# A change to a kernel

A Trainium2 kernel in raw Bass. Each change is traced through the code before it is run; then its result is given, and at the end why.

## The inputs

From the reference program:

~~~python
D_MODEL = 1024
BATCH = 1
SEQ = 512
DEPTH = 1
N_META = 16
BLOCK_Q = 128
A_HEADS = 8
A_HEAD_DIM = 64
A_WIDTH = A_HEADS * A_HEAD_DIM
IDX_HEADS = 8
IDX_DIM = 64
TOPK_MAX = 256
B_HEADS = 8
B_NOPE = 64
B_ROPE = 32
B_V = 64
B_WIDTH = B_HEADS * B_V
Q_LORA = 256
KV_LORA = 128
ROPE_THETA = 10000.0
REL_BUCKETS = 32
REL_MAX_DIST = 128
D_MIX = A_WIDTH + B_WIDTH
IN_SPLITS = (
    A_WIDTH,
    A_WIDTH,
    A_WIDTH,
    A_WIDTH,
    IDX_HEADS * IDX_DIM,
    IDX_DIM,
    IDX_HEADS,
    Q_LORA,
    KV_LORA,
    B_ROPE,
    B_WIDTH,
)
D_IN = sum(IN_SPLITS)
IN_OFFSETS = tuple(int(v) for v in np.cumsum(IN_SPLITS)[:-1])
ALPHA = (2.0 * DEPTH) ** 0.25
BETA = (8.0 * DEPTH) ** -0.25
LN_EPS = 1e-5
RMS_EPS = 1e-6
NEG = float(np.finfo(np.float32).min)
kernel_name = "hymba_dsa_mla_deepnorm"
_drawn_inputs = setup_inputs
def setup_inputs(seed: int = 0) -> dict:
    key = jax.random.key(seed)
    ks = jax.random.split(key, 16)
    f32 = jnp.float32
    nrm = lambda k, shape: jax.random.normal(k, shape, dtype=f32)
    return {
        "x": nrm(ks[0], (BATCH, SEQ, D_MODEL)),
        "meta_tokens": nrm(ks[1], (N_META, D_MODEL)),
        "ln_emb_g": 1.0 + 0.02 * nrm(ks[2], (D_MODEL,)),
        "ln_emb_b": 0.02 * nrm(ks[3], (D_MODEL,)),
        "w_in": nrm(ks[4], (DEPTH, D_MODEL, D_IN)) * D_MODEL ** -0.5,
        "w_uq": nrm(ks[5], (DEPTH, Q_LORA, B_HEADS * (B_NOPE + B_ROPE))) * Q_LORA ** -0.5,
        "q_norm_g": 1.0 + 0.02 * nrm(ks[6], (DEPTH, Q_LORA)),
        "w_ukv": nrm(ks[7], (DEPTH, KV_LORA, B_HEADS * (B_NOPE + B_V))) * KV_LORA ** -0.5,
        "kv_norm_g": 1.0 + 0.02 * nrm(ks[8], (DEPTH, KV_LORA)),
        "rel_bias": 0.2 * nrm(ks[9], (REL_BUCKETS, A_HEADS)),
        "w_out": nrm(ks[10], (DEPTH, D_MIX, D_MODEL)) * (D_MIX ** -0.5) * BETA,
        "ln_post_g": 1.0 + 0.02 * nrm(ks[11], (DEPTH, D_MODEL)),
        "ln_post_b": 0.02 * nrm(ks[12], (DEPTH, D_MODEL)),
    }
def setup_inputs(seed=0):
    import zlib
    import numpy as np
    out = dict(_drawn_inputs(seed))
    spreads = {}
    factors = {'ln_emb_g': 2.732,
     'ln_emb_b': 2.824,
     'q_norm_g': 8.0,
     'kv_norm_g': 8.0,
     'rel_bias': 8.0,
     'ln_post_g': 2.829,
     'ln_post_b': 2.887}
    for name, (base, spread) in spreads.items():
        noise = np.random.default_rng([zlib.crc32(name.encode()), seed]).standard_normal(out[name].shape)
        drawn = base * np.exp(spread * noise) if base else spread * noise
        out[name] = __import__('jax').numpy.asarray(drawn.astype(out[name].dtype))
    for name, factor in factors.items():
        out[name] = (out[name] * factor).astype(out[name].dtype)
    return out
~~~

## The kernel

This version passes the check below. Parts that the changes do not touch are left out, as marked.

~~~python
import math
from contextlib import ExitStack
import concourse.bass as bass
import concourse.mybir as mybir
import numpy as np
F32 = mybir.dt.float32
F32R = mybir.dt.float32r
BF16 = mybir.dt.bfloat16
ALU = mybir.AluOpType
ACT = mybir.ActivationFunctionType
AX_X = mybir.AxisListType.X
P = 128
D = 1024
DC = D // P
META = 16
NQ = 512
T = META + NQ
QT = NQ // P
TILES = [(4, META), (0, P), (1, P), (2, P), (3, P)]
HEADS = 8
HD = 64
PAIRS = HEADS // 2
ROPE = 32
QL = 256
KVL = 128
TOPK = 128
PICKED = TOPK - META
ROUNDS = PICKED // 8
SWAP = [*range(16, 32), *range(16)]
BUCKETS = 32
ALPHA = 2.0 ** 0.25
LN_EPS = 1e-5
RMS_EPS = 1e-6
SCALE_A = HD ** -0.5
SCALE_B = (HD + ROPE) ** -0.5
SCALE_W = HEADS ** -0.5
MASKED = float(2.0 ** 100)
FUTURE = -1e38
TAKEN = -3.4e38
QA, KA, VA, GA, QI, KI, WI, CQ, CKV, KPE, GB = 0, 512, 1024, 1536, 2048, 2560, 2624, 2632, 2888, 3016, 3048
CHUNKS = [(128 * j, min(128, T - 128 * j)) for j in range(5)]
NK = [META + 128 * (i + 1) for i in range(QT)]
POFF = [0, 144, 416, 816]
PW = 1344
SOFF = [800, 0, 1024, 272]
UNITS = [[3, 1, 0], [2]]
CO = [0, 512, 912, 1184, 1328]
IOFF = [896, 1024, 512, 0]
IW = 1280
VECW = 656
RING = 4
RAW = 3
BLOCKS = [("cq", 0), ("cq", 1), ("ckv", 0), ("kk", 0), ("qi", 0), ("qi", 1), ("gate", 0), ("gate", 1), ("qi", 2),
# ... lines 54 to 58 left out
EXTRA = [("out", 4), ("out", 5)]
NB = {b: n for n, b in enumerate(BLOCKS)}
UPQ = [(("uv", 0), 4), (("uqk", 2), 0), (("uqk", 2), 2), (("uqk", 2), 4)]
UPK = [(("uv", 0), 6), (("uv", 0), 7), (("uqk", 2), 6), (("uqk", 2), 7)]
SLOT, PREV = [], []
# ... lines 64 to 73 left out
LOW_BY_DVE = [b in (("out", 0), ("out", 2), ("out", 4)) for b in BLOCKS]
HIGH_BY_DVE = [b in (("cq", 0), ("cq", 1)) for b in BLOCKS]
def last_reader(b):
    kind, n = BLOCKS[b]
    return {"ckv": ("ckv", 0, 1), "kk": ("kk", 0, 1),
            "uqpe": ("qpe", 1, 0), "uv": ("kn", 1, 1), "uqk": ("kn", 3, 1), "va": ("va", n // 2, 4),
            "ka": ("ka", n, 1), "out": ("out", n, 3)}.get(kind, (kind, n, 0))
def schedule():
    order, loaded = [], [0]
    def need(block, extra=0):
        while loaded[0] < len(BLOCKS) and (loaded[0] <= NB[block] or extra):
            prev = PREV[loaded[0]]
            if (prev is not None and ("J",) + last_reader(prev) not in order
                    or BLOCKS[loaded[0]] in EXTRA and ("S", 2 * HEADS - 1) not in order):
                assert loaded[0] > NB[block], (block, BLOCKS[prev])
                break
            extra -= loaded[0] > NB[block]
            order.append(("W", loaded[0]))
            loaded[0] += 1
    def job(kind, n=0, m=0, extra=1):
        block = {"cq": ("cq", 1), "ckv": ("ckv", 0), "kk": ("kk", 0), "qpe": ("uqpe", 0), "uv": ("uv", 0),
                 "qn": UPQ[n % PAIRS][0], "kn": UPK[n % PAIRS][0], "va": ("va", 2 * n + 1)}.get(kind, (kind, n))
        need(block)
        order.append(("J", kind, n, m))
        need(block, extra)
# ... lines 99 to 118 left out
    def pick(count):
        for _ in range(min(count, len(halves))):
            order.append(("TOPK", *halves.pop(0)))
# ... lines 122 to 155 left out
    for g in range(2 * HEADS):
# ... lines 157 to 162 left out
            if g == HEADS - 1:
                jobs = [("qa", 0), ("ka", 0, 0), ("ka", 0, 1)]
        elif more:
            jobs = [("ka", p + 1, 0), ("ka", p + 1, 1)] if g % 2 else [("qa", p + 1)]
        else:
            jobs = [("out", *outs.pop(0)) for _ in range(6 if g % 2 == 0 else 4)]
        pair = (g - 3) // 2 if g >= 3 and g % 2 else None
        late = pair is not None and g >= HEADS - 1 and more or g == HEADS - 1
        order.append(("S", g))
        if g > HEADS and g % 2 and more:
            job(*jobs.pop(0), extra=0)
        order.append(("X", g))
        if g < HEADS:
            pick(1)
        if jobs[0][0] == "qn":
            order.append(("QPE", jobs[0][1]))
            job(*jobs.pop(0), extra=0)
            order[-2:] = order[:-3:-1]
        if pair is not None and not late:
            order += [("PV", pair, 0), ("PV", pair, 1)]
        if g >= HEADS and not more:
            for _ in range(3 if g % 2 == 0 else 2):
                job(*jobs.pop(0))
        order.append(("R", g))
        if HEADS <= g < 2 * HEADS - 2:
            order.append(("FOLD", g - HEADS + 2))
        if g < HEADS and g % 2 == 0:
            pick(1 if g == 0 else 2)
        if g == HEADS - 1:
            assert not halves
            order += [("MASK",), ("BIAS",), ("FOLD", 0), ("FOLD", 1)]
        for n, j in enumerate(jobs):
            if late and n == len(jobs) - 1:
                order.append(("PV", pair, 0))
# ... lines 197 to 220 left out
        job("out", 6, t)
        if t == QT - 1:
            order.append(("LNQ",))
        job("out", 7, t)
        order += [("LNB", t), ("LNC", t)]
    return order
ORDER = schedule()
JOBS = [s[1:] for s in ORDER if s[0] == "J"]
NJ = {j: n for n, j in enumerate(JOBS)}
EMPTY = {"cq": (1, 0), "ckv": (1, 0), "kk": (4, 2), "qi": (1, 1), "gate": (1, 0), "qpe": (0, 2), "uv": (1, 0),
         "qn": (1, 1), "kn": (1, 1), "va": (1, 0), "qa": (2, 2), "ka": (4, 4), "out": (0, 1), "tq": (2, 0)}
BY_ACT, BY_DVE = [0], [0]
for _j in JOBS:
    BY_ACT.append(BY_ACT[-1] + EMPTY[_j[0]][0])
    BY_DVE.append(BY_DVE[-1] + EMPTY[_j[0]][1])
BLOCK_OF = {"cq": lambda n, m: [("cq", 0), ("cq", 1)], "ckv": lambda n, m: [("ckv", 0)],
            "kk": lambda n, m: [("kk", 0)], "qpe": lambda n, m: [("uqpe", 0)], "uv": lambda n, m: [("uv", 0)],
            "qn": lambda n, m: [UPQ[n][0]], "kn": lambda n, m: [UPK[n][0]],
            "va": lambda n, m: [("va", 2 * n), ("va", 2 * n + 1)]}
MIXED = [s[1] for s in ORDER if s[0] == "MIX"]
LAST_JOB = [NJ[last_reader(_b)] for _b in range(len(BLOCKS))]
LAST_IN_JOB = max(n for n, j in enumerate(JOBS) if j[0] not in ("out", "tq"))
TOPK_HALF = [(3,), (0, 1, 2)]
def build(nc, x, meta, ln_emb_g, ln_emb_b, rel_bias, ln_post_g, ln_post_b, weights, gains, onehot, cos_t,
          sin_t, out):
    vec_dram = nc.dram_tensor("bias_vector", (HEADS, VECW), F32, kind="Internal").ap()
    bias_dram = nc.dram_tensor("bias_by_distance", (HEADS, P, VECW), F32, kind="Internal").ap()
    ctx = ExitStack()
    with ctx:
        def sb(name, shape, dt=F32, into=None):
            return (into or ctx).enter_context(nc.sbuf_tensor(name, shape, dt))
        def sem(name):
            return ctx.enter_context(nc.semaphore(name))
        res = sb("res", [P, QT, D])
# ... lines 255 to 278 left out
        mv = sb("mv", [P, 5, 2])
        rstd = sb("rstd", [P, 5])
# ... lines 281 to 319 left out
        post_g, post_b = pr[:, 0, 0:D], pr[:, 1, 0:D]
        oh_sb = iw[0:BUCKETS, 0:VECW]
        vec_sb = mix[0:HEADS, 0:2, :].rearrange("p a n -> p (a n)")[:, 0:VECW]
        ps_s = ctx.enter_context(nc.psum_tensor("ps_s", [P, 1536], F32))
        ps_t = ctx.enter_context(nc.psum_tensor("ps_t", [P, 1024], F32))
        ps_o = ctx.enter_context(nc.psum_tensor("ps_o", [P, 512], F32))
        ps_j = ctx.enter_context(nc.psum_tensor("ps_j", [P, 2, 512], F32))
# ... lines 327 to 336 left out
        post_in = sem("post_in")
# ... lines 338 to 346 left out
        stats = sem("stats")
        root = sem("root")
        xn_done = sem("xn_done")
# ... lines 350 to 354 left out
        shift = sem("shift")
        ln_pool = sem("ln_pool")
        y_pool = sem("y_pool")
# ... lines 358 to 361 left out
        job_mm = sem("job_mm")
        job_act = sem("job_act")
        job_dve = sem("job_dve")
# ... lines 365 to 383 left out
        t_act = sem("t_act")
        t_dve = sem("t_dve")
        o_mm = sem("o_mm")
        o_mix = sem("o_mix")
        mix_h = sem("mix_h")
        mix_l = sem("mix_l")
        ln_s = sem("ln_s")
        y_done = sem("y_done")
        bn_s = sem("bn_s")
        eps = sem("eps")
        kp = sem("kp")
        squared = sem("squared")
        rope_m = sem("rope_m")
        def hbank(c):
            return (ps_s[:, 512:1024], ps_o[:, :], ps_t[:, 512:1024], ps_s[:, 1024:1536])[c % 4]
        def ibank(h, u):
            w = (512, 512, 256)[u]
            if h % 2 == 0:
                return ps_s[:, 512 * u:512 * u + w]
            return ps_o[:, 0:w] if u == 2 else ps_t[:, 512 * u:512 * u + w]
        def vec_bank(n):
            return (ps_s[0:HEADS, 0:512], ps_t[0:HEADS, P:P + VECW - 512])[n]
        def mixed(low_, c):
            if c < 4:
                return (hl if low_ else hh)[:, c, 0:NQ]
            return (mbl if low_ else mbh)[:, c - 4, :]
        def cells(buf, b):
            kind = BLOCKS[b][0]
            rows = 4 if kind == "uqpe" else DC
            cols = {"kk": HD + ROPE + HEADS}.get(kind, P)
            return buf[:, 0:rows, 0:cols]
        def raw_of(b):
            return cells(raw[:, b % RAW, :, :], b)
        def ring_of(high, b):
            buf, slot = (wh if high else wl), SLOT[b]
            if slot >= RING:
                buf, slot = (wxh if high else wxl), slot - RING
            return cells(buf[:, :, slot * P:slot * P + P], b)
        def low_made(eng, b):
            eng.wait_ge(w_low, max(LOW_BY_DVE[:b + 1].count(False), 2))
            if any(LOW_BY_DVE[:b + 1]):
                eng.wait_ge(w_low_dve, LOW_BY_DVE[:b + 1].count(True))
        def slot_free(eng, b):
            if PREV[b] is not None:
                eng.wait_ge(job_mm, LAST_JOB[PREV[b]] + 1)
            if SLOT[b] >= RING:
                eng.wait_ge(s_min, 8 * HEADS)
        def high_made(eng, b):
            if HIGH_BY_DVE[b]:
                eng.wait_ge(w_high_dve, HIGH_BY_DVE[:b + 1].count(True))
            else:
                eng.wait_ge(w_high, HIGH_BY_DVE[:b + 1].count(False))
        def low_part(eng, b, done):
            high_made(eng, b)
            slot_free(eng, b)
            eng.tensor_tensor(ring_of(False, b), raw_of(b), ring_of(True, b).bitcast(F32),
                              ALU.subtract).then_inc(done, 1)
        def high_part(act, b):
            act.wait_ge(raw_in[b % RAW], 16 * (b // RAW + 1))
            slot_free(act, b)
            act.activation(ring_of(True, b), raw_of(b), ACT.Copy).then_inc(w_high, 1)
        def q_free(act, kind, n):
            if kind == "qi" and n >= 2:
                act.wait_ge(i_mm, 3 * (n - 1))
            if kind == "qa":
                act.wait_ge(i_mm, 3 * PAIRS)
                if n >= 2:
                    act.wait_ge(s_mm, 2 * (HEADS + 2 * n - 2))
        def k_free(act, n):
            if n:
                act.wait_ge(s_mm, 2 * (HEADS + 2 * n))
            else:
                act.wait_ge(s_mm, 2 * HEADS)
                act.wait_ge(job_mm, NJ["kn", PAIRS - 1, 1] + 1)
                act.wait_ge(rope_t, 2)
                act.wait_ge(low_dve, 3)
                act.wait_ge(kp, 5)
                act.wait_ge(qpe_in, 32 * PAIRS)
# ... lines 462 to 492 left out
        def _(pool):
# ... lines 494 to 507 left out
            for stage, *arg in ORDER:
                if stage == "W":
                    if arg[0] == 0:
                        pool.wait_ge(w_high_dve, 2)
                        for n in range(0, DC, DC // 2):
                            c = slice(n, n + DC // 2)
                            pool.tensor_tensor(wl[:, c, 0:2 * P].rearrange("p c (b n) -> p b c n", b=2), raw[:, 0:2, c, :],
                                               wh[:, c, 0:2 * P].rearrange("p c (b n) -> p b c n", b=2).bitcast(F32),
                                               ALU.subtract).then_inc(w_low, 1)
                    elif arg[0] > 1 and not LOW_BY_DVE[arg[0]]:
                        low_part(pool, arg[0], w_low)
                elif stage == "RES":
# ... lines 520 to 522 left out
                    if arg[0] % 2 == 0:
                        pool.tensor_tensor(res[:, t, :], res[:, t, :], emb_g, ALU.mult).then_inc(res_done, 1)
                    else:
                        pool.wait_ge(res_done, 2 * t + 1)
                        pool.tensor_tensor(res[:, t, :], res[:, t, :], emb_b, ALU.add).then_inc(res_done, 1)
                elif stage == "KPE":
                    k0, k1 = k_b[HD:HD + ROPE, 0, :], k_b[HD:HD + ROPE, 1, :]
# ... lines 530 to 532 left out
                    pool.wait_ge(tab_in, 32)
                    pool.tensor_tensor(k1, k1, cos_sb[HD:HD + ROPE, :], ALU.mult).then_inc(kp, 1)
                    pool.tensor_tensor(k0, k0, sin_sb[HD:HD + ROPE, :], ALU.mult).then_inc(kp, 1)
                    pool.wait_ge(kp, 3)
                    pool.tensor_tensor(k0, k0, k1, ALU.add).then_inc(kp, 1)
                    pool.wait_ge(kp, 4)
                    pool.tensor_copy(k1, k0).then_inc(kp, 1)
# ... lines 540 to 545 left out
                elif stage == "R":
                    g = arg[0]
                    k = g % 2
                    for n, i in enumerate(UNITS[0] + UNITS[1]):
                        a = pr[:, k, POFF[i]:POFF[i] + NK[i]]
                        if n in (0, 3):
                            pool.wait_ge(r_done, 2 * g + (1 if n == 0 else 2))
                        pool.tensor_scalar(a, a, rden[:, k, n:n + 1], 1.0, ALU.mult, ALU.mult).then_inc(scaled, 1)
                elif stage == "FOLD":
                    h = arg[0]
                    pool.wait_ge(bias_in[h], 16)
                    if h == 0:
                        pool.wait_ge(masked, QT + 1)
                    if h >= 2:
                        pool.wait_ge(s_min, 4 * (HEADS + h - 1))
                    for i in range(QT):
                        s = slice(POFF[i], POFF[i] + NK[i])
                        pool.tensor_tensor(bm[:, h % 2, s], bias[:, h % 4, T - NK[i]:T], mask[:, s],
                                           ALU.add).then_inc(folded, 1)
                elif stage == "LNC" and arg[0] < QT - 1:
                    t = arg[0]
                    y = res[:, t, :]
                    pool.wait_ge(post_in, 32)
                    pool.wait_ge(xn_done, 5 + t + 1)
                    pool.tensor_tensor(y, y, post_g, ALU.mult).then_inc(ln_pool, 1)
                    pool.wait_ge(ln_pool, t + 1)
                    pool.tensor_tensor(y, y, post_b, ALU.add).then_inc(y_pool, 1)
        @block.scalar
        def _(act):
            def spread_bias(h):
                src = bass.AP(bias_dram.tensor, h * P * VECW, [[VECW - 1, P], [1, T]])
                if h >= 4:
                    act.wait_ge(folded, QT * (h - 3))
                act.dma_start(bias[:, h % 4, :], src).then_inc(bias_in[h], 16)
            for n in range(6):
                if n < 5:
                    t, r = TILES[n]
                    act.wait_ge(stats, n + 1)
                    act.activation(rstd[0:r, t:t + 1], mv[0:r, t, 1:2], ACT.Sqrt, bias=eps_ln[0:r, 0:1]).then_inc(root, 1)
                if n:
                    t, r = TILES[n - 1]
                    src = x_meta if t == 4 else res[:, t, :]
                    act.wait_ge(shift, 2 * n)
                    act.activation(src[0:r, :], src[0:r, :], ACT.Identity, bias=nmr[0:r, t:t + 1],
                                   scale=rstd[0:r, t:t + 1]).then_inc(xn_done, 1)
            act.wait_ge(par_in, 32)
            for c in range(DC):
                if c % 2:
                    act.wait_ge(x_t, c + 2)
                    act.activation(hbank(c), hbank(c), ACT.Identity, bias=bcol[:, c:c + 1],
                                   scale=gcol[:, c:c + 1]).then_inc(h_aff_act, 1)
                    act.wait_ge(h_aff_act, c // 2 + 1)
                else:
                    act.wait_ge(h_aff, c // 2 + 1)
                act.activation(hh[:, c, META:T], hbank(c), ACT.Copy).then_inc(h_high, 1)
                if c == 3:
                    high_part(act, 2)
            for stage, *arg in ORDER:
                if stage == "W":
                    if arg[0] >= 3:
                        high_part(act, arg[0])
                elif stage == "J":
                    kind, n, m = arg
                    j = NJ[kind, n, m]
                    bank = ps_j[:, j % 2, :]
                    if EMPTY[kind][0]:
                        act.wait_ge(job_mm, j + 1)
                    if kind == "cq":
                        act.activation(cq_t[:, n, :], bank, ACT.Copy).then_inc(job_act, 1)
                    elif kind == "ckv":
                        act.activation(ckv_t[:, 264 * m:264 * m + 264], bank[:, 0:264], ACT.Copy).then_inc(job_act, 1)
                    elif kind == "kk":
                        for v in range(2):
                            act.activation(ki[HD * v:HD * v + HD, 0, 264 * m:264 * m + 264], bank[0:HD, 0:264],
# ... lines 620 to 625 left out
                    elif kind == "qi":
                        q_free(act, kind, n)
                        act.activation(qs[:, n % 2, 0, :], bank, ACT.Copy, scale=SCALE_A).then_inc(job_act, 1)
                    elif kind == "qa":
                        q_free(act, kind, n)
                        for e in range(2):
                            act.activation(qs[0:HD, n % 2, e, :], bank[HD * e:HD * e + HD, :], ACT.Copy,
                                           scale=-SCALE_A).then_inc(job_act, 1)
                    elif kind == "gate":
                        if n == 0:
# ... lines 636 to 640 left out
                    elif kind == "qn":
                        if n:
                            act.wait_ge(s_mm, 4 * n)
                        act.activation(q_b[0:HD, 0, :], bank[0:HD, :], ACT.Copy, scale=-SCALE_B).then_inc(job_act, 1)
                    elif kind == "kn":
                        if n:
# ... lines 647 to 696 left out
                elif stage == "SS":
                    act.wait_ge(ss_mm, 2)
                    for m in range(2):
                        act.activation(rkv[:, 264 * m:264 * m + 264], ps_s[:, 512 + 512 * m:776 + 512 * m], ACT.Sqrt,
                                       bias=eps_rms[:, 0:1], scale=1.0 / KVL).then_inc(root, 1)
                elif stage == "CAST" and arg[0] == 0:
                    for c in range(2):
# ... lines 704 to 708 left out
                elif stage == "WI":
                    act.wait_ge(wi_mm, 1)
                    act.activation(wi[:, :, :], ps_o[:, 0:QT * HEADS].rearrange("p (t h) -> p t h", t=QT),
                                   ACT.Copy, scale=SCALE_W).then_inc(wi_cp, 1)
                elif stage == "I":
                    h = arg[0]
# ... lines 715 to 720 left out
                elif stage == "X":
                    g = arg[0]
                    k = g % 2
                    for n, i in enumerate(UNITS[0] + UNITS[1]):
                        act.wait_ge(s_min, 4 * g + (3 if n < 3 else 4))
                        if n == 0 and 2 <= g <= HEADS:
                            act.wait_ge(job_mm, NJ["tq", g - 2, 0] + 1)
                        if n == 0 and g >= 2:
                            act.wait_ge(r_done, 2 * (g - 1))
# ... lines 730 to 737 left out
                elif stage == "TP":
# ... lines 739 to 741 left out
                    if g >= 2:
                        act.wait_ge(o_mm, g // 2)
                    act.activation(pt[:, k, 0:512], ps_t[:, 0:512], ACT.Copy).then_inc(t_act, 1)
                elif stage == "MIX":
                    c = arg[0]
                    act.wait_ge(o_mix, PAIRS + 1 + c if c < 4 else c - 3)
                    if c < 4:
                        act.wait_ge(job_mm, LAST_IN_JOB + 1)
                    else:
                        act.wait_ge(o_mm, PAIRS)
                    act.activation(mixed(False, c), mix[:, c, :], ACT.Copy).then_inc(mix_h, 1)
                elif stage == "LNB":
                    t = arg[0]
                    act.wait_ge(stats, 5 + t + 1)
                    act.activation(rstd[:, t:t + 1], mv[:, t, 1:2], ACT.Sqrt, bias=eps_ln[:, 0:1]).then_inc(root, 1)
                    if t < QT - 1:
                        act.wait_ge(shift, 10 + 2 * t + 2)
                        y = res[:, t, :]
                        act.activation(y, y, ACT.Identity, bias=nmr[:, t:t + 1], scale=rstd[:, t:t + 1]).then_inc(xn_done, 1)
        @block.vector
        def _(dve):
            dve.memset(eps_ln[:, :], LN_EPS).then_inc(eps, 1)
            dve.memset(eps_rms[:, :], RMS_EPS).then_inc(eps, 1)
            dve.wait_ge(eps, 2)
            for n in range(6):
# ... lines 767 to 772 left out
                if n:
                    u, q = TILES[n - 1]
                    dve.wait_ge(root, n)
                    dve.reciprocal(rstd[0:q, u:u + 1], rstd[0:q, u:u + 1]).then_inc(shift, 1)
                if n < 5:
                    dve.wait_ge(bn_s, 2 * n + 2)
                    dve.bn_aggr(mv[0:r, t, :], st[0:r, t, :, :].rearrange("p a b -> p (a b)")).then_inc(stats, 1)
                if n:
                    dve.wait_ge(shift, 2 * n - 1)
                    dve.scalar_tensor_tensor(out=nmr[0:q, u:u + 1], in0=mv[0:q, u, 0:1], scalar=-1.0,
                                             in1=rstd[0:q, u:u + 1], op0=ALU.mult, op1=ALU.mult).then_inc(shift, 1)
            mt = iw[:, 1024:1024 + P].rearrange("p (c n) -> p c n", c=DC)
            pm = ps_t[:, 0:P].rearrange("p (c n) -> p c n", c=DC)
            dve.wait_ge(par_in, 32)
            dve.wait_ge(x_t, 1)
            dve.tensor_tensor(mt, pm, gcol[:, :].unsqueeze(2).broadcast_to((P, DC, META)), ALU.mult).then_inc(meta_s, 1)
            dve.wait_ge(meta_s, 1)
            dve.tensor_tensor(mt, mt, bcol[:, :].unsqueeze(2).broadcast_to((P, DC, META)), ALU.add).then_inc(meta_s, 1)
            dve.wait_ge(meta_s, 2)
            dve.tensor_copy(hh[:, :, 0:META], mt).then_inc(meta_s, 1)
            dve.wait_ge(meta_s, 3)
            dve.tensor_tensor(hl[:, :, 0:META], mt, hh[:, :, 0:META].bitcast(F32), ALU.subtract).then_inc(meta_s, 1)
            for n in range(2):
                dve.wait_ge(raw_in[n], 16)
                dve.tensor_copy(ring_of(True, n), raw_of(n)).then_inc(w_high_dve, 1)
            for n in range(DC + 1):
                if n < DC and n % 2 == 0:
                    dve.wait_ge(x_t, n + 2)
                    dve.tensor_scalar(hbank(n), hbank(n), gcol[:, n:n + 1], bcol[:, n:n + 1], ALU.mult,
                                      ALU.add).then_inc(h_aff, 1)
                if n:
                    c = n - 1
                    dve.wait_ge(h_high, c + 1)
                    dve.tensor_tensor(hl[:, c, META:T], hbank(c), hh[:, c, META:T].bitcast(F32),
                                      ALU.subtract).then_inc(h_low, 1)
            for stage, *arg in ORDER:
                if stage == "W":
                    if LOW_BY_DVE[arg[0]]:
                        low_part(dve, arg[0], w_low_dve)
                elif stage == "J":
                    kind, n, m = arg
                    j = NJ[kind, n, m]
                    bank = ps_j[:, j % 2, :]
                    if EMPTY[kind][1]:
                        dve.wait_ge(job_mm, j + 1)
                    if kind == "cq":
                        dve.wait_ge(job_act, BY_ACT[j + 1])
                        dve.tensor_tensor(cq_sq[:, n, :], cq_t[:, n, :], cq_t[:, n, :], ALU.mult).then_inc(squared, 1)
                    elif kind == "ckv":
                        s = slice(264 * m, 264 * m + 264)
                        dve.wait_ge(job_act, BY_ACT[j + 1])
                        dve.tensor_tensor(ckv_sq[:, s], ckv_t[:, s], ckv_t[:, s], ALU.mult).then_inc(squared, 1)
                    elif kind == "kk":
                        dve.wait_ge(job_act, BY_ACT[j] + 2)
                        s = slice(264 * m, 264 * m + 264)
                        for v in range(2):
                            dve.tensor_tensor(ki[HD * v:HD * v + HD, 1, s], bank[0:HD, 0:264],
                                              ki[HD * v:HD * v + HD, 0, s].bitcast(F32),
                                              ALU.subtract).then_inc(job_dve, 1)
                    elif kind == "qi":
                        dve.wait_ge(job_act, BY_ACT[j] + 1)
                        dve.scalar_tensor_tensor(out=qs[:, n % 2, 1, :], in0=bank, scalar=SCALE_A,
                                                 in1=qs[:, n % 2, 0, :].bitcast(F32), op0=ALU.mult,
                                                 op1=ALU.subtract).then_inc(job_dve, 1)
                    elif kind == "qa":
                        for e in range(2):
                            dve.wait_ge(job_act, BY_ACT[j] + e + 1)
                            dve.scalar_tensor_tensor(out=qs[HD:P, n % 2, e, :], in0=bank[HD * e:HD * e + HD, :],
                                                     scalar=-SCALE_A,
                                                     in1=qs[0:HD, n % 2, e, :].bitcast(F32),
                                                     op0=ALU.mult, op1=ALU.subtract).then_inc(job_dve, 1)
                    elif kind == "qpe":
                        dve.wait_ge(tab_in, 32)
                        dve.wait_ge(normed, 3)
                        if n:
                            dve.wait_ge(rope_t, n)
                        dve.stream_shuffle(tmp[:, 1, :], bank, SWAP).then_inc(job_dve, 1)
                        dve.scalar_tensor_tensor(out=tmp[:, 0, :], in0=bank, scalar=-SCALE_B, in1=cos_sb[:, META:T],
                                                 op0=ALU.mult, op1=ALU.mult).then_inc(job_dve, 1)
                        dve.wait_ge(job_dve, BY_DVE[j + 1])
                        dve.scalar_tensor_tensor(out=tmp[:, 1, :], in0=tmp[:, 1, :], scalar=-SCALE_B,
                                                 in1=sin_sb[:, META:T], op0=ALU.mult, op1=ALU.mult).then_inc(rope_m, 1)
                        dve.wait_ge(rope_m, n + 1)
                        dve.tensor_tensor(qpe[:, n, :], tmp[:, 0, :], tmp[:, 1, :], ALU.add).then_inc(rope_t, 1)
                    elif kind == "qn":
                        if n:
                            dve.wait_ge(s_mm, 4 * n)
                        dve.tensor_scalar(q_b[0:HD, 1, :], bank[HD:P, :], -SCALE_B, None, ALU.mult).then_inc(job_dve, 1)
                    elif kind == "kn":
                        if n:
                            dve.wait_ge(s_mm, 4 * n)
                        dve.tensor_copy(k_b[0:HD, 1, 264 * m:264 * m + 264], bank[HD:P, 0:264]).then_inc(job_dve, 1)
                    elif kind == "ka":
                        s = slice(264 * m, 264 * m + 264)
# ... lines 867 to 929 left out
                elif stage == "MASK":
                    for half in range(2):
                        dve.wait_ge(topk[half], 2 * len(TOPK_HALF[half]) * ROUNDS)
                    for i in range(QT):
                        dve.tensor_scalar(mask[:, POFF[i] + META:POFF[i] + NK[i]],
                                          iw[:, IOFF[i]:IOFF[i] + P * (i + 1)], TAKEN, MASKED, ALU.is_gt,
                                          ALU.mult).then_inc(masked, 1)
                    dve.wait_ge(masked, QT)
                    dve.tensor_tensor(mask[:, 0:144], mask[:, 0:144], causal[:, :], ALU.add).then_inc(masked, 1)
                elif stage == "S":
                    g = arg[0]
# ... lines 941 to 945 left out
                    if g >= HEADS:
                        dve.wait_ge(job_mm, NJ["tq", g - 2, 0] + 1)
                    n = 0
                    for u, tiles in enumerate(UNITS):
# ... lines 950 to 968 left out
                elif stage == "TP":
# ... lines 970 to 977 left out
                    sm = ps_t[0:META, 896:1024].rearrange("p (i c) -> p i c", i=QT)[:, :, META:2 * META]
                    for i in range(QT):
                        last = dve.tensor_copy(pt[0:META, k, CO[i + 1]:CO[i + 1] + META], sm[:, i, :])
                    last.then_inc(t_dve, 1)
                elif stage == "PV" and arg[1]:
                    c = (arg[0] + PAIRS) % DC
                    dve.wait_ge(o_mm, arg[0] + 1)
                    dve.wait_ge(job_act, BY_ACT[NJ["gate", c, 0] + 1])
                    dve.tensor_tensor(mix[:, c, :], ps_o[:, :], mix[:, c, :], ALU.mult).then_inc(o_mix, 1)
                elif stage == "MIX":
                    c = arg[0]
                    dve.wait_ge(mix_h, MIXED.index(c) + 1)
                    if c >= 4:
                        dve.wait_ge(masked, QT + 1)
                        dve.wait_ge(rope_t, 2)
                    dve.tensor_tensor(mixed(True, c), mix[:, c, :], mixed(False, c).bitcast(F32),
                                      ALU.subtract).then_inc(mix_l, 1)
                elif stage == "LNA":
                    t = arg[0]
                    dve.wait_ge(job_dve, BY_DVE[NJ["out", 5, t] + 1])
                    if t < QT - 1:
                        dve.bn_stats(st[:, t, 0, :], res[:, t, 0:512]).then_inc(bn_s, 1)
                    else:
                        for n in range(2):
                            dve.bn_stats(st4[:, n, :], res[:, t, 256 * n:256 * n + 256]).then_inc(bn_s, 1)
                elif stage == "LNQ":
                    dve.wait_ge(job_dve, BY_DVE[NJ["out", 6, QT - 1] + 1])
                    dve.bn_stats(st4[:, 2, :], res[:, QT - 1, 512:768]).then_inc(bn_s, 1)
                elif stage == "LNB" and arg[0] < QT - 1:
                    t = arg[0]
                    dve.wait_ge(job_dve, BY_DVE[NJ["out", 7, t] + 1])
                    dve.bn_stats(st[:, t, 1, :], res[:, t, 512:1024]).then_inc(bn_s, 1)
                    dve.wait_ge(bn_s, 10 + 2 * t + 2)
                    dve.bn_aggr(mv[:, t, :], st[:, t, :, :].rearrange("p a b -> p (a b)")).then_inc(stats, 1)
                    dve.wait_ge(root, 8 + t + 1)
                    dve.reciprocal(rstd[:, t:t + 1], rstd[:, t:t + 1]).then_inc(shift, 1)
                    dve.wait_ge(shift, 10 + 2 * t + 1)
                    dve.scalar_tensor_tensor(out=nmr[:, t:t + 1], in0=mv[:, t, 0:1], scalar=-1.0,
                                             in1=rstd[:, t:t + 1], op0=ALU.mult, op1=ALU.mult).then_inc(shift, 1)
                elif stage == "LNB":
                    t = QT - 1
                    dve.wait_ge(job_dve, BY_DVE[NJ["out", 7, t] + 1])
                    dve.bn_stats(st4[:, 3, :], res[:, t, 768:1024]).then_inc(bn_s, 1)
                    dve.wait_ge(bn_s, 10 + 2 * t + 4)
                    dve.bn_aggr(mv[:, t, :], st4[:, :, :].rearrange("p a b -> p (a b)")).then_inc(stats, 1)
                    dve.wait_ge(post_in, 32)
                    dve.wait_ge(stats, 5 + QT)
                    for n in range(2):
                        y = res[:, t, 512 * n:512 * n + 512]
                        dve.scalar_tensor_tensor(out=y, in0=y, scalar=mv[:, t, 0:1], in1=post_g[:, 512 * n:512 * n + 512],
                                                 op0=ALU.subtract, op1=ALU.mult).then_inc(ln_s, 1)
                    dve.wait_ge(root, 8 + t + 1)
                    dve.reciprocal(rstd[:, t:t + 1], rstd[:, t:t + 1]).then_inc(shift, 1)
                    dve.wait_ge(shift, 10 + 2 * t + 1)
                    for n in range(2):
                        y = res[:, t, 512 * n:512 * n + 512]
                        dve.wait_ge(ln_s, n + 1)
                        dve.scalar_tensor_tensor(out=y, in0=y, scalar=rstd[:, t:t + 1], in1=post_b[:, 512 * n:512 * n + 512],
                                                 op0=ALU.mult, op1=ALU.add).then_inc(y_done, 1)
        @block.tensor
        def _(pe):
            pe.wait_ge(made, 2)
            pe.wait_ge(xn_done, 1)
            for c in range(DC):
                last = pe.transpose(ps_t[:, c * META:(c + 1) * META], x_meta[:, c * P:(c + 1) * P],
# ... lines 1043 to 1046 left out
            for n, (a, b) in enumerate([(0, 512), (512, VECW)]):
                if n:
                    pe.wait_ge(meta_s, 1)
                pe.matmul(vec_bank(n), rb[:, :], oh_sb[:, a:b], start=True, stop=True).then_inc(vec_mm, 1)
            pe.wait_ge(xn_done, 5)
            def spread(c):
                for t in range(QT):
                    last = pe.transpose(hbank(c)[:, t * P:(t + 1) * P], res[:, t, c * P:(c + 1) * P], ident[:, :])
                last.then_inc(x_t, 1)
# ... lines 1056 to 1058 left out
            pe.wait_ge(meta_s, 4)
            def passes(dst, weights, states, rows, flip=False, ready=None, part=(True, True)):
                (wa, wb), (ha, hb) = weights, states
                n, count = 0, 3 * len(rows)
                for r in rows:
                    if ready:
                        ready(r)
                    for w, h in ((wa, ha), (wa, hb), (wb, ha)):
                        a, b = (h(r), w(r)) if flip else (w(r), h(r))
                        last = pe.matmul(dst, a, b, start=n == 0 and part[0], stop=n == count - 1 and part[1])
                        n += 1
                return last
            def both(high, low_, f):
                return (lambda r: f(high, r)), (lambda r: f(low_, r))
            def output_part(n, m, start, end):
                high, low_, s = wh, wl, SLOT[NB["out", n]] * P
                if s >= RING * P:
                    high, low_, s = wxh, wxl, s - RING * P
                base = 4 if n < 4 else 0
                def ready(i):
                    pe.wait_ge(mix_h, MIXED.index(base + i) + 1)
                    pe.wait_ge(mix_l, MIXED.index(base + i) + 1)
                dst = ps_j[:, NJ["out", n, m] % 2, 0:256].rearrange("p (a n) -> p a n", a=2)
                return passes(dst, both(high, low_, lambda x, i: x[:, 2 * i:2 * i + 2, s:s + P]),
                              both(False, True, lambda x, i: mixed(x, base + i)[:, m * P:m * P + P]), range(start, end),
                              flip=True, ready=ready if n in (0, 4, 5) and m == 0 else None, part=(start == 0, end == 4))
            for stage, *arg in ORDER:
                if stage == "EARLY":
                    n = 4 + arg[0]
                    j = NJ["out", n, 0]
                    high_made(pe, NB["out", n])
                    low_made(pe, NB["out", n])
                    pe.wait_ge(job_act, BY_ACT[j - 1])
                    pe.wait_ge(job_dve, BY_DVE[j - 1])
                    output_part(n, 0, 0, 3)
                elif stage == "J":
                    kind, n, m = arg
                    j = NJ[kind, n, m]
                    bank = ps_j[:, j % 2, :]
                    if kind == "tq":
                        pe.wait_ge(job_act, BY_ACT[j - 1])
                        pe.wait_ge(job_dve, BY_DVE[j - 1])
                        for i, (t, c) in enumerate([(2, 2), (3, 2), (3, 3)]):
                            a = POFF[t] + P * c
                            last = pe.transpose(bank[:, i * P:(i + 1) * P], pr[:, n % 2, a:a + P], ident[:, :])
                        last.then_inc(job_mm, 1)
                        continue
                    b = max(NB[x] for x in BLOCK_OF.get(kind, lambda n, m, k=kind: [(k, n)])(n, m))
# ... lines 1107 to 1127 left out
                            pe.wait_ge(h_low, DC)
                            for k in range(2):
                                for w, x in ((wh, hh), (wl, hh), (wh, hl)):
                                    last = pe.matmul(ps_j[:, k, :], w[:, DC - 1, k * P:k * P + P], x[:, DC - 1, META:T],
                                                     start=False, stop=x is hl)
                                last.then_inc(job_mm, 1)
                        continue
                    high_made(pe, b)
                    low_made(pe, b)
                    if j >= 2:
                        pe.wait_ge(job_act, BY_ACT[j - 1])
                        if BY_DVE[j - 1]:
                            pe.wait_ge(job_dve, BY_DVE[j - 1])
                    s = SLOT[first] * P
                    if kind in ("va", "out"):
                        w = 256
                        if kind == "out":
                            early = n in (4, 5) and m == 0
                            last = output_part(n, m, 3 if early else 0, 4)
# ... lines 1147 to 1189 left out
                elif stage == "WI":
                    pe.wait_ge(job_act, BY_ACT[NJ["kk", 0, 1] + 1])
                    for t in range(QT):
                        last = pe.transpose(ps_o[:, HEADS * t:HEADS * t + HEADS], wit[:, t * P:(t + 1) * P],
# ... lines 1194 to 1310 left out
        elif kind in ("uqpe", "uv", "uqk"):
# ... lines 1312 to 1329 left out
def tables():
    half = BUCKETS // 2
    k = np.arange(VECW)
    dist = np.maximum(np.where(k <= T, NK[-1] - P - k, NK[-1] - P + VECW - k), 0)
    far = half + (np.log(np.maximum(dist, 1).astype(np.float32) / np.float32(half))
                  / np.float32(math.log(128 / half)) * np.float32(BUCKETS - half)).astype(np.int32)
    bucket = np.where(dist < half, dist, np.minimum(far, BUCKETS - 1))
    onehot = (np.arange(BUCKETS)[:, None] == bucket[None, :]).astype(np.float32)
    freq = np.float32(10000.0) ** (-np.arange(0, ROPE, 2, dtype=np.float32) / np.float32(ROPE))
    ang = np.arange(T, dtype=np.float32)[None, :] * freq.astype(np.float32)[:, None]
    cos, sin = np.cos(ang), np.sin(ang)
    return onehot, np.tile(np.concatenate([cos, cos]), (4, 1)), np.tile(np.concatenate([-sin, sin]), (4, 1))
NAMES = ["x", "meta_tokens", "ln_emb_g", "ln_emb_b", "rel_bias", "ln_post_g", "ln_post_b"]
def kernel(**inputs):
# ... lines 1344 to 1353 left out
    args = [nc.dram_tensor(n, a.shape, mybir.dt.from_np(a.dtype), kind="ExternalInput").ap()
            for n, a in arrays.items()]
    out = nc.dram_tensor("out", (1, NQ, D), F32, kind="ExternalOutput").ap()
# ... lines 1357 to 1360 left out
~~~

## The check

Each version is built for the chip and then run in the instruction-level simulator with its race detector on. The run must end, and the outputs must be finite and agree with the reference within bounds. A version can fail by a data race, a semaphore race, a deadlock, NaN or inf, wrong values, a read of memory that it has not written, or a refusal by the build. The simulator fills memory that was never written with NaN and refuses most reads of bytes that still belong to an earlier tile.

## Change 1, to the kernel above

~~~diff
--- before.py
+++ after.py
@@ -169,6 +169,8 @@
         pair = (g - 3) // 2 if g >= 3 and g % 2 else None
         late = pair is not None and g >= HEADS - 1 and more or g == HEADS - 1
         order.append(("S", g))
+        if HEADS + 2 <= g < HEADS + 6:
+            order.append(("MIXL", 4 + g - HEADS - 2))
         if g > HEADS and g % 2 and more:
             job(*jobs.pop(0), extra=0)
         order.append(("X", g))
@@ -182,8 +184,10 @@
             order += [("PV", pair, 0), ("PV", pair, 1)]
         if g >= HEADS and not more:
             for _ in range(3 if g % 2 == 0 else 2):
-                job(*jobs.pop(0))
+                job(*jobs.pop(0), extra=int(g % 2 == 0))
         order.append(("R", g))
+        if g == 2 * HEADS - 1:
+            need(BLOCKS[0], 1)
         if HEADS <= g < 2 * HEADS - 2:
             order.append(("FOLD", g - HEADS + 2))
         if g < HEADS and g % 2 == 0:
@@ -227,6 +231,9 @@
 ORDER = schedule()
 JOBS = [s[1:] for s in ORDER if s[0] == "J"]
 NJ = {j: n for n, j in enumerate(JOBS)}
+TAIL = min(n for n, j in enumerate(JOBS) if j[0] == "out" and j[1] >= 4)
+def tail_bank(j):
+    return (j - TAIL) % 4 if j >= TAIL else None
 EMPTY = {"cq": (1, 0), "ckv": (1, 0), "kk": (4, 2), "qi": (1, 1), "gate": (1, 0), "qpe": (0, 2), "uv": (1, 0),
          "qn": (1, 1), "kn": (1, 1), "va": (1, 0), "qa": (2, 2), "ka": (4, 4), "out": (0, 1), "tq": (2, 0)}
 BY_ACT, BY_DVE = [0], [0]
@@ -392,6 +399,7 @@
         bn_s = sem("bn_s")
         eps = sem("eps")
         kp = sem("kp")
+        centred = sem("centred")
         squared = sem("squared")
         rope_m = sem("rope_m")
         def hbank(c):
@@ -401,6 +409,10 @@
             if h % 2 == 0:
                 return ps_s[:, 512 * u:512 * u + w]
             return ps_o[:, 0:w] if u == 2 else ps_t[:, 512 * u:512 * u + w]
+        def job_bank(j):
+            if tail_bank(j) in (2, 3):
+                return ps_t[:, 512 * tail_bank(j) - 1024:512 * tail_bank(j) - 512]
+            return ps_j[:, tail_bank(j) if j >= TAIL else j % 2, :]
         def vec_bank(n):
             return (ps_s[0:HEADS, 0:512], ps_t[0:HEADS, P:P + VECW - 512])[n]
         def mixed(low_, c):
@@ -562,6 +574,12 @@
                         s = slice(POFF[i], POFF[i] + NK[i])
                         pool.tensor_tensor(bm[:, h % 2, s], bias[:, h % 4, T - NK[i]:T], mask[:, s],
                                            ALU.add).then_inc(folded, 1)
+                elif stage == "LNC" and arg[0] == QT - 2:
+                    t = arg[0]
+                    y = res[:, t, :]
+                    pool.wait_ge(post_in, 32)
+                    pool.wait_ge(xn_done, 5 + t + 1)
+                    pool.tensor_tensor(y, y, post_b, ALU.add).then_inc(y_pool, 1)
                 elif stage == "LNC" and arg[0] < QT - 1:
                     t = arg[0]
                     y = res[:, t, :]
@@ -607,7 +625,7 @@
                 elif stage == "J":
                     kind, n, m = arg
                     j = NJ[kind, n, m]
-                    bank = ps_j[:, j % 2, :]
+                    bank = job_bank(j)
                     if EMPTY[kind][0]:
                         act.wait_ge(job_mm, j + 1)
                     if kind == "cq":
@@ -754,7 +772,12 @@
                     t = arg[0]
                     act.wait_ge(stats, 5 + t + 1)
                     act.activation(rstd[:, t:t + 1], mv[:, t, 1:2], ACT.Sqrt, bias=eps_ln[:, 0:1]).then_inc(root, 1)
-                    if t < QT - 1:
+                    if t == QT - 2:
+                        act.wait_ge(centred, 2)
+                        act.wait_ge(shift, 10 + 2 * t + 1)
+                        y = res[:, t, :]
+                        act.activation(y, y, ACT.Identity, scale=rstd[:, t:t + 1]).then_inc(xn_done, 1)
+                    elif t < QT - 2:
                         act.wait_ge(shift, 10 + 2 * t + 2)
                         y = res[:, t, :]
                         act.activation(y, y, ACT.Identity, bias=nmr[:, t:t + 1], scale=rstd[:, t:t + 1]).then_inc(xn_done, 1)
@@ -812,7 +835,7 @@
                 elif stage == "J":
                     kind, n, m = arg
                     j = NJ[kind, n, m]
-                    bank = ps_j[:, j % 2, :]
+                    bank = job_bank(j)
                     if EMPTY[kind][1]:
                         dve.wait_ge(job_mm, j + 1)
                     if kind == "cq":
@@ -984,7 +1007,7 @@
                     dve.wait_ge(o_mm, arg[0] + 1)
                     dve.wait_ge(job_act, BY_ACT[NJ["gate", c, 0] + 1])
                     dve.tensor_tensor(mix[:, c, :], ps_o[:, :], mix[:, c, :], ALU.mult).then_inc(o_mix, 1)
-                elif stage == "MIX":
+                elif stage == "MIXL" or stage == "MIX" and arg[0] < 4:
                     c = arg[0]
                     dve.wait_ge(mix_h, MIXED.index(c) + 1)
                     if c >= 4:
@@ -1009,8 +1032,17 @@
                     dve.bn_stats(st[:, t, 1, :], res[:, t, 512:1024]).then_inc(bn_s, 1)
                     dve.wait_ge(bn_s, 10 + 2 * t + 2)
                     dve.bn_aggr(mv[:, t, :], st[:, t, :, :].rearrange("p a b -> p (a b)")).then_inc(stats, 1)
+                    if t == QT - 2:
+                        dve.wait_ge(post_in, 32)
+                        dve.wait_ge(stats, 5 + t + 1)
+                        for n in range(2):
+                            y = res[:, t, 512 * n:512 * n + 512]
+                            dve.scalar_tensor_tensor(out=y, in0=y, scalar=mv[:, t, 0:1], in1=post_g[:, 512 * n:512 * n + 512],
+                                                     op0=ALU.subtract, op1=ALU.mult).then_inc(centred, 1)
                     dve.wait_ge(root, 8 + t + 1)
                     dve.reciprocal(rstd[:, t:t + 1], rstd[:, t:t + 1]).then_inc(shift, 1)
+                    if t == QT - 2:
+                        continue
                     dve.wait_ge(shift, 10 + 2 * t + 1)
                     dve.scalar_tensor_tensor(out=nmr[:, t:t + 1], in0=mv[:, t, 0:1], scalar=-1.0,
                                              in1=rstd[:, t:t + 1], op0=ALU.mult, op1=ALU.mult).then_inc(shift, 1)
@@ -1028,7 +1060,7 @@
                                                  op0=ALU.subtract, op1=ALU.mult).then_inc(ln_s, 1)
                     dve.wait_ge(root, 8 + t + 1)
                     dve.reciprocal(rstd[:, t:t + 1], rstd[:, t:t + 1]).then_inc(shift, 1)
-                    dve.wait_ge(shift, 10 + 2 * t + 1)
+                    dve.wait_ge(shift, 10 + 2 * t)
                     for n in range(2):
                         y = res[:, t, 512 * n:512 * n + 512]
                         dve.wait_ge(ln_s, n + 1)
@@ -1078,7 +1110,7 @@
                 def ready(i):
                     pe.wait_ge(mix_h, MIXED.index(base + i) + 1)
                     pe.wait_ge(mix_l, MIXED.index(base + i) + 1)
-                dst = ps_j[:, NJ["out", n, m] % 2, 0:256].rearrange("p (a n) -> p a n", a=2)
+                dst = job_bank(NJ["out", n, m])[:, 0:256].rearrange("p (a n) -> p a n", a=2)
                 return passes(dst, both(high, low_, lambda x, i: x[:, 2 * i:2 * i + 2, s:s + P]),
                               both(False, True, lambda x, i: mixed(x, base + i)[:, m * P:m * P + P]), range(start, end),
                               flip=True, ready=ready if n in (0, 4, 5) and m == 0 else None, part=(start == 0, end == 4))
@@ -1094,7 +1126,7 @@
                 elif stage == "J":
                     kind, n, m = arg
                     j = NJ[kind, n, m]
-                    bank = ps_j[:, j % 2, :]
+                    bank = job_bank(j)
                     if kind == "tq":
                         pe.wait_ge(job_act, BY_ACT[j - 1])
                         pe.wait_ge(job_dve, BY_DVE[j - 1])
@@ -1134,7 +1166,12 @@
                         continue
                     high_made(pe, b)
                     low_made(pe, b)
-                    if j >= 2:
+                    if j >= TAIL + 4:
+                        pe.wait_ge(job_dve, BY_DVE[j - 3])
+                    elif tail_bank(j) in (2, 3):
+                        pe.wait_ge(t_act, 2 * HEADS)
+                        pe.wait_ge(t_dve, 2 * HEADS)
+                    elif j >= 2:
                         pe.wait_ge(job_act, BY_ACT[j - 1])
                         if BY_DVE[j - 1]:
                             pe.wait_ge(job_dve, BY_DVE[j - 1])
~~~

### Trace

1. Hunks in order.
 - schedule: `MIXL` 4..7 after `S` 10..13. Late `out` jobs get `extra=int(g % 2 == 0)`. `need(BLOCKS[0], 1)` after `R` 15.
 - `TAIL`, `tail_bank`, `job_bank`: tail jobs rotate over four banks, `ps_j` 0 and 1, then both halves of `ps_t`.
 - New semaphore `centred`.
 - Pool: `LNC` for t=2 is only `+ post_b`.
 - ACT, DVE, PE: `bank = job_bank(j)`.
 - ACT `LNB` t=2: waits `centred` 2 and `shift` 15, then scales only.
 - DVE: `MIX` low parts for c>=4 move to `MIXL`. `LNB` t=2 centres and skips `nmr`. The t=3 wait becomes `10 + 2 * t`.
 - PE: `output_part` writes `job_bank`, and tail jobs have new bank-free waits.

2. Does the `shift` count still fit? The opening loop gives two increments for each of five tiles, 10 in all. LNB 0 gives 11 and 12, LNB 1 gives 13 and 14, LNB 2 gives only the reciprocal, 15, and LNB 3 gives 16. ACT at t=2 waits for `10 + 2 * t + 1` = 15, and DVE at t=3 waits for `10 + 2 * t` = 16. Every increment comes from DVE in order. The counts agree.

3. Is the t=2 arithmetic right and ordered? DVE waits `bn_s`, aggregates, waits `stats` 8, then writes (y-mean)*g in two halves, each incrementing `centred`. The earlier `bn_stats` reads of y are complete, because `bn_aggr` waited on `bn_s`. ACT waits `centred` 2 and `shift` 15 and multiplies by rstd. Pool waits `xn_done` 8 and adds `post_b`. That is ((y-mean)*g)*rstd+b, the same value as before. `post_g` is read after `post_in` 32. The operands are [P,512] SBUF tensors at partition 0 with a [P,1] scalar, which is legal.

4. `ln_pool` reaches 1 at t=0 and 2 at t=1, and t=2 no longer uses it. `y_pool` still gets its third increment. The `continue` sits in the stage loop, outside the `for n` loop, so it skips only the `nmr` part. ACT's `root` increments are untouched, and DVE's wait for `8 + t + 1` stays.

5. Can `MIXL` starve? DVE waits `mix_h >= MIXED.index(c) + 1`, which ACT raises at `MIX` after `o_mix` c-3 and `o_mm` 4. Pair 3 belongs to g=9 and its second PV is late there, so its product can exist before `MIXL` at g=10. The positions of the `MIX` entries are left out. Even if one stood after `X` 10, ACT's `X` needs `s_min` from `S` 10 and `r_done` from `R` 8, which DVE has issued before `MIXL`. No cycle is visible.

6. Does `mix_l` keep its count order? ACT's `MIX` c<4 waits for `LAST_IN_JOB`, a `ka` job. `more` lasts to g=13, so that job is at g=13, after the position of `MIXL` 7. Low parts 4..7 therefore come first on DVE, as the PE waits assume if `MIXED` begins 4..7. The waits for `masked` and `rope_t` move along with the write.

7. Load changes: `need(BLOCKS[0], 1)` has its block loaded already, so it only tries one extra. Its loop stops on a `PREV` reader not yet ordered, or for `EXTRA` before `S` 15. At `R` 15, `S` 15 is ordered. Slots are left out, but `slot_free` guards the writers.

8. Are the `ps_t` banks free for tail banks 2 and 3? Jobs TAIL+2 and TAIL+3 wait `t_act` 16 and `t_dve` 16. Each of the sixteen TP stages raises both once, and the last DVE copy raises `t_dve`. No later user of `ps_t` shows. For j>=TAIL+4, `BY_DVE[j - 3]` covers jobs through j-4, the previous holder. `out` is emptied by DVE only, per `EMPTY` (0, 1). This closes.

9. Do the first two tail jobs fit the switch from `j % 2`? `EARLY` 0 waits `BY_DVE[j - 1]`, which covers jobs through TAIL-2, then writes with start=True. Before the change, job TAIL and job TAIL-2 shared a bank by parity. Now job TAIL always has `ps_j` bank 0, so the wait is right only if TAIL is even.

10. Counting jobs before TAIL from printed facts: cq 2, ckv 2, kk 2, qi 4, gate 8 and qpe 2 make 20. uv takes 5, one per entry of `CHUNKS` (its bank is 512 wide for all eight heads), giving 25. qn 4 gives 29, kn 8 gives 37, va 2 x 5 gives 47, qa 4 gives 51, ka 8 gives 59. tq 16, one per head, gives 75. The `out` jobs with n<4 are 4 x 4, giving 91. The uv count and the place of all n<4 jobs before TAIL are inferred, since those schedule lines are left out.

11. Could a tq come after TAIL? `out` 4 needs mix chunk 3, hence PV 7, hence tq 15, so no. Could n<4 jobs come later? `LNA` reads columns 0:512 after `out` 5 of its tile, so they precede it at least per tile. Between `EARLY` and its J no job may use the bank. All sixteen before TAIL is the natural reading.

12. With TAIL = 91, job 90 has bank 90 % 2 = 0 and job 91 has tail bank 0, the same one. `EARLY` 0 waits `job_dve >= BY_DVE[90]`, which includes job 89 but not job 90. PE may then overwrite bank 0 while DVE is still to read job 90. The PSUM page says that PE write and DVE read in one bank and quadrant at once collide and that hardware does not arbitrate. `EARLY` 1 waits `BY_DVE[91]`, but that comes after `EARLY` 0.

13. Does another wait close it? `ready(i)` makes PE wait for `mix_l` of chunks 0, 1 and 2. The first matmul, i=0, waits only for chunk 0's low part. It orders the write after job 90's read only if DVE meets `MIX` 0 after job 90. Pair 4 is finished around g=11 and the last in-job is at g=13, so `MIX` 0 can stand well before the last n<4 outputs. The place is left out, so this stays open but leans against closing.

14. Weighing: the layernorm, `shift`, `ps_t` and four-bank waits close. The one place not closed is the parity at the switch, where the inferred TAIL is odd and `EARLY` 0 writes bank 0 without waiting for job 90. That would be met as an unordered PE write against a DVE read in PSUM. The forecast is a data race, with real doubt because the count rests partly on unseen schedule lines.

Verdict before the run: it fails with a data race (chance of passing: 48 in 100).

### Result

The version failed with a data race.

~~~text
PsumBankConflict: PSUM bank conflict (core 0): PE WRITE(ps_j) and the earlier DVE READ(ps_j) both use PSUM bank 6, partitions 0-31, and nothing orders them: the earlier instruction is DVE instruction #516 and engine PE is only synchronized with DVE instructions through #515.
Prior Instruction I-2202 : DVE TensorScalarPtr wait:S[job_mm]>=91 out=[dt.float32@res_set+3840:[[4096, 128], [1, 256]]] in=[dt.float32@res_set+3840:[[4096, 128], [1, 256]], 1.189207115002721, dt.float32@ps_j_set:[[1024, 128], [1, 256]]] op0=AluOpType.mult reverse0=False op1=AluOpType.add reverse1=False apply_transpose=False is_tensor_scalar_addr=False is_scalar_tensor_tensor=True is_tensor_tensor_scan=False negate_second_output=False  update:S[job_dve]++1
Current Instruction I-4681 :  PE Matmult wait:S[mix_l]>=5 out=[dt.float32@ps_j_set:[[1024, 128], [1, 256]]] in=[dt.float32r@wxh_set:[[2048, 128], [256, 2], [1, 128]], dt.float32r@hh_set:[[4224, 128], [1, 128]]] start_tensor_calc=True stop_tensor_calc=False tile_size=(128, 128) tile_position=(0, 0) 
~~~

## Trying a fix

Step 12 found this: DVE #516, waiting `job_mm` 91, is job 90's read of `ps_j` 0, and the PE matmul at `mix_l` 5 is `EARLY` 0 writing for job 91. A repair can give job 91 bank 1, last held by job 89.

~~~diff
--- before.py
+++ after.py
@@ -413,5 +413,5 @@
             if tail_bank(j) in (2, 3):
                 return ps_t[:, 512 * tail_bank(j) - 1024:512 * tail_bank(j) - 512]
-            return ps_j[:, tail_bank(j) if j >= TAIL else j % 2, :]
+            return ps_j[:, j % 2, :]
         def vec_bank(n):
             return (ps_s[0:HEADS, 0:512], ps_t[0:HEADS, P:P + VECW - 512])[n]
~~~

Job 91 takes `ps_j` 1, whose holder, job 89, `EARLY` 0's wait for `BY_DVE[90]` covers. Job 92 takes `ps_j` 0 after `BY_DVE[91]`, which includes job 90. A rotation of four keeps parity, so each bank still returns after four jobs and `BY_DVE[j - 3]` stays right. The `ps_t` banks do not move. The doubt left is a later fault in the tail that this one hid, since the run stopped at `EARLY` 0. Chance of passing: 86 in 100.

The patched version passed the check.

The run confirms that keeping parity across the switch removes the reported conflict; the patched version was not run on a chip. The patch cures the fault and gives up none of the change: the four-bank rotation stays, `EARLY` 0 still need not wait for job 90 to be emptied, and no wait is added. The `ps_t` banks, `MIXL` and the t=2 layernorm passed with it but were not tested alone. Bank 1 for job 91 was one repair, not the only one: a wait of `EARLY` 0 for `BY_DVE[91]`, which includes job 90, would order the write too.

## Why change 1 failed

The rule is the PSUM page's: a PE write and a DVE read of one bank and quadrant must be ordered. `BY_DVE[j - 1]` counts jobs 0 to j-2, so it protects a writer only where job j-1 holds another bank. Before the change `j % 2` supplied that at every index.

A chip would be exposed too. The PSUM page says that the hardware does not arbitrate such a collision and that the read can return wrong data; whether timing makes them meet was not run.

The trace in hindsight. The forecast was right, though at 48 in 100 it was close to even. Step 12 decided it, on the parity question of step 9 and the count of step 10: 20 + 5 + 4 + 8 + 10 + 4 + 8 + 16 + 16 = 91, which agrees with job 90 as the last one before `TAIL`.

Steps 10 and 11 rested on left-out schedule lines, as did positions used in steps 5 to 8 and 13. Step 11's inference from `LNA` is too wide: columns 0:512 concern `out` 0 and 1, not `out` 2 and 3. The result settles the doubt of step 13: the wait for `mix_l` did not order the write after job 90's read. The wait for `mix_l` 5 also shows chunk 0 fifth in `MIXED`, which fits the condition in step 6.

To carry over. When a rotation of banks or buffers changes at some job index, work out for each bank its last holder under the old rule and its first under the new one, parity included. Then check that the first writer's waits cover the last read of the previous holder.
